# A change to a kernel

A Trainium2 kernel in raw Bass. Each change is traced through the code before it is run; then its result is given, and at the end why.

## The inputs

From the reference program:

~~~python
D_MODEL = 1024
BATCH = 1
SEQ = 256
DEPTH = 1
HEAD_DIM = 64
NSA_HEADS = 8
NSA_KV_GROUPS = 2
NSA_HPG = NSA_HEADS // NSA_KV_GROUPS
NSA_WIDTH = NSA_HEADS * HEAD_DIM
NSA_KV_WIDTH = NSA_KV_GROUPS * HEAD_DIM
CMP_LEN = 32
CMP_STRIDE = 16
CMP_HIDDEN = 2 * HEAD_DIM
SLC_BLOCK = 64
SLC_TOPN = 16
WINDOW = 512
MOBA_HEADS = 8
MOBA_WIDTH = MOBA_HEADS * HEAD_DIM
MOBA_BLOCK = 256
MOBA_TOPK = 3
TOTAL_HEADS = NSA_HEADS + MOBA_HEADS
Q_CHUNK = 32
RMS_EPS = 1e-6
COL_WIDTHS = (NSA_WIDTH, 6 * NSA_KV_WIDTH, 3 * NSA_HEADS, NSA_WIDTH, 3 * MOBA_WIDTH, MOBA_WIDTH, 2 * D_MODEL)
IN_COLS = NSA_WIDTH + 6 * NSA_KV_WIDTH + 3 * NSA_HEADS + NSA_WIDTH + 3 * MOBA_WIDTH + MOBA_WIDTH + 2 * D_MODEL
GRID_W = 64
CTX_LEN = 256
H_A = 8
KV_A = 2
G_A = H_A // KV_A
DH_A = 64
WINDOW_2 = 128
BLOCK = 128
BAND = BLOCK + 2 * WINDOW_2
H_B = 8
NOPE_B = 64
ROPE_B = 32
V_B = 64
Q_RANK = 384
KV_RANK = 256
MLA_SCALE = (NOPE_B + ROPE_B) ** -0.5
W_QA = H_A * DH_A
W_KA = KV_A * DH_A
def setup_inputs(seed=0):
    out = dict(first_inputs(seed))
    for name, value in second_inputs(seed + 1).items():
        if name != "x":
            out[name + "_2"] = value
    return out
def setup_inputs(seed=0):
    import zlib
    import numpy as np
    out = dict(_drawn_inputs(seed))
    spreads = {}
    factors = {'cmp_pe_k': 8.0,
     'ctx_2': 4.127,
     'b_mod_2': 8.0,
     'norm_attn_2': 8.0,
     'norm_ffn_2': 8.0,
     'sink_2': 8.0,
     'q_norm_2': 8.0,
     'kv_norm_2': 8.0,
     'w_q_up_2': 4.202}
    for name, (base, spread) in spreads.items():
        noise = np.random.default_rng([zlib.crc32(name.encode()), seed]).standard_normal(out[name].shape)
        drawn = base * np.exp(spread * noise) if base else spread * noise
        out[name] = __import__('jax').numpy.asarray(drawn.astype(out[name].dtype))
    for name, factor in factors.items():
        out[name] = (out[name] * factor).astype(out[name].dtype)
    return out
~~~

## The kernel

This version passes the check below. Parts that the changes do not touch are left out, as marked.

~~~python
from contextlib import ExitStack
import numpy as np
import concourse.bass as bass
from concourse import mybir
F32 = mybir.dt.float32
F32R = mybir.dt.float32r
ALU = mybir.AluOpType
ACT = mybir.ActivationFunctionType
AX_X = mybir.AxisListType.X
P = 128
S = 256
TOK = S // P
D = 1024
KC = D // P
HD = 64
EPS = 1e-6
FAR = 1e30
# ... lines 18 to 21 left out
CMPW = 16
# ... lines 23 to 30 left out
E = 16
CAP = 32
# ... lines 33 to 35 left out
STREAM = (["W0", "W1", "W2", "W3", "W4", "M0", "WC", "W5", "M1", "W6", "M2", "W7", "M3", "W8", "M4", "W9", "M5",
           "WA", "M6", "W10", "M7", "W11", "M8", "WB", "M9", "C0", "M10", "WO0", "M11", "WO1", "C1", "KU0",
           "X2", "X1", "X0", "QU", "KU1", "OUT0", "OUT1"]
          + [f"{m}{g}.{i}" for g in range(NG) for m in ("G", "U", "D") for i in range(4)])
# ... lines 40 to 42 left out
LATE = {"KU0": 0, "X2": 1, "X1": 0, "X0": 1, "QU": 0, "KU1": 1, "OUT0": 2, "OUT1": 3}
# ... lines 44 to 46 left out
        return EXPERT_CYCLE[(n - N_DENSE) % len(EXPERT_CYCLE)]
    return n % 2 if n < SECOND else LATE.get(STREAM[n], (1, 4, 0)[(n - SECOND) % 3])
BUFFER = [buffer_of(n) for n in range(len(STREAM))]
# ... lines 50 to 56 stand in the diff
         "wa01", "wa11", "gB00", "gB10", "cxT00", "cxT01", "cxT10", "cxT11", "gB01", "gB11",
         "wb00", "wb10", "ck0", "ck1", "wb01", "wb11", "mT00", "mT10", "mT01", "mT11", "modT1",
         "wo00", "cc0", "cc1", "wo10", "clT", "wo01", "wo11", "ckv00", "ckv01", "ckv10", "ckv11", "hT00", "hT01",
         "bG0", "bG1", "modT2", "bF0", "bF1", "hT10", "hT11", "kc0", "kc1", "kc2", "kc3",
# ... lines 61 to 70 left out
LAST_USE = {"W0": "qa1", "W1": "kvs", "W2": "va1", "W3": "qb1", "W4": "kb1", "W5": "vb1", "W6": "za1", "W7": "zb1",
            "W8": "gA10", "W9": "gA11", "W10": "gB10", "W11": "gB11", "WA": "wa11", "WB": "wb11", "WC": "cH",
            "C0": "ck1", "C1": "cc1", "KU0": "ckv11", "WO0": "wo10", "WO1": "wo11", "X2": "xa12", "X1": "xa11",
            "X0": "xa10", "QU": "qu11", "KU1": "xkv11", "OUT0": "ou10", "OUT1": "ou11"}
NSA, WIN, MOBA = range(3)
# ... lines 76 to 78 left out
def schedule():
    out = []
    for name in DENSE:
        for k in range(1, len(SPLIT)):
            if LAST_USE[SPLIT[k - 1]] == name and SPLIT[k] not in SPLIT_AFTER.values():
# ... lines 84 to 87 left out
        if name in SPLIT_AFTER:
            k = SPLIT.index(SPLIT_AFTER[name])
            out.append(("split", (k, sum(i == ("split", (k, q)) for i in out for q in range(4)))))
        if name in MOD_AFTER:
            out.append(("mod", MOD_AFTER[name]))
# ... lines 93 to 110 left out
def build(nc, A, out):
    ctx = ExitStack()
    with ctx:
        def sem(name):
            return ctx.enter_context(nc.semaphore(name))
# ... lines 116 to 130 left out
        tabs = sb("tabs", 4096)
# ... lines 132 to 135 left out
        vc = vvc[:, 1536:6656]
# ... lines 137 to 140 left out
        modr = sb("modr", 1536)
        rope = lat[:, 1792:2176]
        small = sb("small", 1400)
        used = {}
        def view(tensor, start, cols, pattern=None, **sizes):
            v = tensor[:, start:start + cols]
            return v.rearrange(pattern, **sizes) if pattern else v
        def tiny(cols):
            a = used.get("small", 0)
            used["small"] = a + cols
            assert a + cols <= 1400
            return small[:, a:a + cols]
# ... lines 153 to 202 left out
        kvT = view(vc, 0, 512, "p (i s) -> p i s", i=2)
        kv2 = view(vc, 512, 1024, "p (i g s) -> p i g s", i=2, g=2)
        blk = view(vc, 1536, 960, "p (i l n) -> p i l n", i=2, l=LP)
        cE = view(vc, 2496, 256)
        cH = view(vc, 2752, 256)
        hkT = view(vc, 3008, 30)
        hvR = view(vc, 3072, 256, "p (g h n) -> p g h n", g=2, h=4)
        w2k = view(vc, 3328, 128)
        w2v = view(vc, 3456, 64)
        kcD = view(vc, 3520, 32, "p (g n) -> p g n", g=2)
        vcD = view(vc, 3552, 512, "p (g d) -> p g d", g=2)
        cB = view(vc, 4064, 256)
        cM = view(vc, 4320, 256)
        cS = view(vc, 4576, 256)
        cP = view(vc, 512, 512, "p (i h n) -> p i h n", i=4, h=4)
        cPT = view(vc, 1024, 512, "p (i q) -> p i q", i=4)
        pe = view(vc, 4832, 32, "p (i l) -> p i l", i=2)
        spn = sp[:, :].rearrange("p (u b k) -> p u b k", u=2, b=2)
        ptn = pt[:, :].rearrange("p (u b k) -> p u b k", u=2, b=2)
        post = view(vc, 2048, 1024)
        hcT = zz[:, :].rearrange("p (c s) -> p c s", c=KC)
        hfull = hcT
        cn = view(vc, 0, 2048, "p (t d) -> p t d", t=TOK)
# ... lines 226 to 231 left out
        gG = view(vc, 3072, 1024)
        gF = view(vc, 4096, 1024)
        vm = view(vc, 0, 2048, "p (t h d) -> p t h d", t=2 * TOK, h=HB)
# ... lines 235 to 240 left out
        kmT = tabs[:, :].rearrange("p (h s) -> p h s", h=HB)
        wB = view(modr, 0, 1024, "p (t k) -> p t k", t=TOK)
        oT = zz[:, :].rearrange("p (c s) -> p c s", c=KC)
# ... lines 244 to 249 stand in the diff
        oh = view(modr, 0, 1024, "p (t s) -> p t s", t=TOK)
        ohv = view(pt, 0, 1024, "p (t s) -> p t s", t=TOK)
        ohT = view(qk, 4096, 1024, "p (g s) -> p g s", g=NG)
        hE = view(sp, 0, 512)
        hA = view(sp, 512, 512)
        hT = view(sp, 1024, 512)
        yE = view(pt, 0, 1024)
# ... lines 257 to 263 stand in the diff
        kvn = tiny(2)
        sink = tiny(8)
        iota = tiny(CAP)
        wr = tiny(KC * E).rearrange("p (c e) -> p c e", c=KC)
        cc = tiny(2 * KC)
        ccE = tiny(2 * KC)
        csil = tiny(KC * 32).rearrange("p (c v) -> p c v", c=KC)
        gates = tiny(48).rearrange("p (t i) -> p t i", t=TOK)
        ss = tiny(16)
        rs = tiny(16)
        half = tiny(4)
        mx = tiny(8).rearrange("p (u i) -> p u i", u=2)
        nm = tiny(8).rearrange("p (u i) -> p u i", u=2)
        sums = tiny(48).rearrange("p (u i) -> p u i", u=12)
        rc = tiny(48).rearrange("p (u i) -> p u i", u=12)
        cst = tiny(48).rearrange("p (i n) -> p i n", i=3)
        mx2 = tiny(32)
        nm2 = tiny(32)
        sm2 = tiny(32)
        sk2 = tiny(32)
        rc2 = tiny(32)
        scl = tiny(4 * KC).rearrange("p (i c) -> p i c", i=4)
        aff = tiny(32).rearrange("p (t e) -> p t e", t=TOK)
        slt = tiny(32).rearrange("p (t e) -> p t e", t=TOK)
        rst = tiny(8)
        affT = view(pt, 1024, 256)
        work = view(pt, 1280, 256)
        top8 = tiny(8)
# ... lines 292 to 294 left out
        bank = [ctx.enter_context(nc.psum_tensor(f"bank{i}", [P, 512], F32)) for i in range(8)]
        DB = bank[0:2]
        MB = bank[2]
# ... lines 298 to 300 left out
        OB = (VB, MB)
# ... lines 302 to 309 left out
        const_in = sem("const_in")
        nsa_table_in = sem("nsa_table_in")
        moba_table_in = [sem(f"moba_table_in{i}") for i in range(2)]
# ... lines 313 to 320 stand in the diff
        zeroed = sem("zeroed")
        picked = sem("picked")
        kp_zeroed = sem("kp_zeroed")
# ... lines 324 to 335 left out
        mod_kept = sem("mod_kept")
# ... lines 337 to 389 left out
        def D_(name):
            return DB[BANK_OF[name]]
        def filled(eng, name):
            eng.wait_ge(d_ready[BANK_OF[name]], USE_OF[name])
        def kept(eng, name):
            eng.wait_ge(d_free[BANK_OF[name]], USE_OF[name])
# ... lines 396 to 423 left out
        def leave(ins, name):
            ins.then_inc(d_free[BANK_OF[name]], 1)
        def bc(t, n):
            return t.rearrange("p (k n) -> p k n", n=1).to_broadcast([P, t.shape[1], n])
        def over(t, n):
            return t.rearrange("p (n k) -> p n k", n=1).to_broadcast([P, n, t.shape[1]])
# ... lines 430 to 440 left out
        def unit_turned(eng, u, copy):
            eng.wait_ge(u_turn, u + 1)
            if u >= 8:
                eng.wait_ge(u_pv, u // 4 - 1)
            q = u % 2
            return copy(pT[u // 4 % 2][:, u // 2 % 2, :, q * P:(q + 1) * P],
                        TB[u % 2][:, :].rearrange("p (i q) -> p i q", i=4))
        block = ctx.enter_context(nc.Block())
        @block.sync
        def _(eng):
            stream = A["stream"]
            for t in range(TOK):
                eng.dma_start(xn[:, t, :], A["x"][t * P:(t + 1) * P, :]).then_inc(x_in[t], 16)
            for n, name in enumerate(STREAM):
# ... lines 455 to 476 left out
                if name == STREAM[-1]:
                    both = [t_.rearrange("p (e h n) -> p e h n", e=EG, h=2) for t_ in (slot(name), stream[n, :, :])]
                    for h in range(2):
# ... lines 480 to 491 stand in the diff
            eng.wait_ge(out_done, 16 * TOK)
        @block.scalar
        def _(eng):
            act = nc.scalar
            steps = [0]
            def own(ins):
                steps[0] += 1
                ins.then_inc(act_step, 1)
                eng.wait_ge(act_step, steps[0])
            eng.dma_start(ident[:, :], A["ident"]).then_inc(early_in, 16)
            eng.dma_start(gcol, A["norm_pre"]).then_inc(early_in, 16)
            def copy(dst, src, name=None, scale=1.0):
                ins = act.activation(dst, src, ACT.Copy, scale=scale)
                if name:
                    leave(ins, name)
                return ins
# ... lines 508 to 510 left out
                    eng.wait_ge(squares, n_sq[0])
                act.activation(junk, src, ACT.Square, accum_out=ss[:, k:k + 1]).then_inc(squares, 1)
                n_sq[0] += 1
            for t in range(TOK):
# ... lines 515 to 521 stand in the diff
                for dst, name in constants:
                    eng.dma_start(dst, A[name]).then_inc(const_in, 16)
                eng.dma_start(sink, A["sink"].to_broadcast([P, 8])).then_inc(const_in, 16)
            def turned_mod(name, dst, add, mult):
                filled(eng, name)
                t = int(name[-2])
                for c in range(4):
                    k = 4 + c
                    ins = act.activation(dst[:, k, t * P:(t + 1) * P], D_(name)[:, c * P:(c + 1) * P], ACT.Identity,
                                         bias=add[:, k:k + 1], scale=mult[:, k:k + 1])
                leave(ins, name)
            for kind, n in SCHEDULE:
                if kind == "split":
# ... lines 535 to 540 left out
                    copy(quarter(weight_parts, name, q), quarter(slot(name), name, q)).then_inc(split_a, 1)
                elif kind == "score":
                    u = n
                    eng.wait_ge(maxed, u + 1)
                    for b in range(2):
                        for q in range(TOK):
                            k = spn[:, u % 2, b, P * q:P + S * q]
                            ins = act.activation(k, k, ACT.Exp, bias=nm[:, u % 2, 2 * b + q:2 * b + q + 1],
                                                 accum_out=sums[:, u, 2 * b + q:2 * b + q + 1])
                    ins.then_inc(exps, 1)
                elif kind == "turn":
# ... lines 552 to 555 left out
                    copy(ptn[:, u % 2, 0, :], TB[0][:, 0:CAUSAL]).then_inc(turned_a, 1)
                elif kind == "dense":
# ... lines 558 to 567 left out
                    elif name in ("qa0", "qa1", "qb0", "qb1"):
# ... lines 569 to 572 left out
                        dst = qaT if name[1] == "a" else qbT
                        copy(dst[:, 2 * i:2 * i + 2, :], D_(name)[:, :].rearrange("p (j s) -> p j s", j=2), name, HD ** -0.5)
# ... lines 575 to 577 left out
                    elif name in ("va0", "va1"):
# ... lines 579 to 582 left out
                        if t == 1:
                            eng.wait_ge(const_in, 16 * (len(constants) + 1))
                            act.activation(ccE, cc, ACT.Tanh, scale=0.5).then_inc(cond_tanh, 1)
# ... lines 586 to 591 left out
                    elif name in ("za0", "za1", "zb0", "zb1"):
                        filled(eng, name)
                        dst = za if name[1] == "a" else zb
                        act.activation(dst[:, int(name[2]), :], D_(name)[:, :], ACT.Tanh, scale=0.5)\
                           .then_inc(tanhs, 1)
                    elif name[:2] in ("gA", "gB"):
# ... lines 598 to 601 left out
                        leave(act.activation(eg[:, t, 512 * h:512 * h + 512], D_(name)[:, :], ACT.Tanh, scale=0.5), name)
# ... lines 603 to 608 left out
                    elif name == "cP":
                        filled(eng, name)
                        copy(cPT, D_(name)[:, :].rearrange("p (i q) -> p i q", i=4), name)
                    elif name[:3] in ("yaT", "ybT"):
                        filled(eng, name)
                        t = int(name[3])
                        copy((yaT if name[1] == "a" else ybT)[:, :, t * P:(t + 1) * P], D_(name)[:, :].rearrange("p (c s) -> p c s", c=4), None, 0.5)\
                            .then_inc(high_ready, 1)
                    elif name[:2] == "mT":
                        filled(eng, name)
                        t, h = int(name[2]), int(name[3])
                        copy(uhigh[:, 4 * h:4 * h + 4, t * P:(t + 1) * P],
                             D_(name)[:, :].rearrange("p (c s) -> p c s", c=4), None, 0.5).then_inc(high_ready, 1)
                    elif name in ("cxT01", "cxT11"):
                        turned_mod(name, hcT, mc[:, 1, 0:8], scl[:, 1, :])
                    elif name in ("hT01", "hT11"):
                        turned_mod(name, hfull, mc[:, 0, 0:8], scl[:, 0, :])
                        kept(eng, name)
                        t = int(name[2])
                        copy(uhigh[:, 4:8, t * P:(t + 1) * P], hfull[:, 4:8, t * P:(t + 1) * P]).then_inc(high_ready, 1)
                    elif name in ("ck0", "ck1"):
                        filled(eng, name)
                        copy(pc[:, int(name[2]), 0:256], D_(name)[:, 0:256], name)
                    elif name in ("cc0", "cc1"):
                        filled(eng, name)
                        t = int(name[2])
                        copy(pc[:, t, 256:544], D_(name)[:, 0:288], name)
                        kept(eng, name)
                        sum_squares(pc[:, t, 256:512], 6 + t, pt[:, 0:256])
                    elif name[:2] == "wo":
                        filled(eng, name)
                        t, h = int(name[2]), int(name[3])
                        copy(rn[:, t, 512 * h:512 * h + 512], D_(name)[:, :], name)
                        if h == 1:
                            kept(eng, f"wo{t}0")
                            kept(eng, name)
                            sum_squares(rn[:, t, :], 4 + t, sp[:, 0:D])
# ... lines 646 to 656 stand in the diff
                        w = 512 if h < 2 else 416
                        copy(px[:, t, 512 * h:512 * h + w], D_(name)[:, 0:w], name)
                        if h == 1:
# ... lines 660 to 663 left out
                    elif name in ("qwT0", "qwT1"):
                        filled(eng, name)
                        t = int(name[3])
                        copy(qwT[:, :, t * P:(t + 1) * P], D_(name)[:, :].rearrange("p (j s) -> p j s", j=4), name,
                             HD ** -0.5)
                    elif name[:2] == "qu":
# ... lines 670 to 672 left out
                        copy(qcat[:, t, :, :].rearrange("p h d -> p (h d)")[:, 480 * h:480 * h + w], D_(name)[:, 0:w], name)
                    elif name[:3] in ("ckv", "xkv"):
# ... lines 675 to 678 left out
                        copy(kcat[:, tk, 4 * h:4 * h + 4, 0:NOPE], src[:, :, 0:64])
                        leave(copy(vm[:, tk, 4 * h:4 * h + 4, :], src[:, :, 64:128]), name)
                        if name == "ckv11":
                            eng.wait_ge(x1_ready, 2)
                            sum_squares(xn[:, 1, :], 9, sp[:, 0:D])
                    elif name[:2] in ("qm", "kx", "kc") and int(name[2]) % 2 == 0:
                        filled(eng, name)
                        copy(mla_turned(name), D_(name)[0:QK, :].rearrange("p (h s) -> p h s", h=2), name)
            def soften(u):
                eng.wait_ge(u_neg, u + 1)
                if u < 16:
                    act.activation(sp3[:, u % 3, :], sp3[:, u % 3, :], ACT.Exp, bias=nm2[:, u:u + 1],
                                   accum_out=sm2[:, u:u + 1]).then_inc(u_exp, 1)
                    h = (u // 2) % 2 * 4 + u // 4
                    act.activation(sk2[:, u:u + 1], sink[:, h:h + 1], ACT.Exp, bias=nm2[:, u:u + 1]).then_inc(u_sink, 1)
                else:
                    eng.wait_ge(u_turn, u - 2)
                    act.activation(sp3[:, u % 3, :], SB[u % 2][:, :], ACT.Exp, bias=nm2[:, u:u + 1], scale=MLA_SCALE,
                                   accum_out=sm2[:, u:u + 1]).then_inc(u_exp, 1)
            for r in range(36):
                if r < 32:
                    soften(r)
                if 2 <= r < 34 and not vector_turns(r - 2):
                    unit_turned(eng, r - 2, copy).then_inc(u_turned_a, 1)
                if r % 4 == 2 and r >= 10 or r == 35:
                    p = 7 if r == 35 else (r - 10) // 4
                    eng.wait_ge(u_pv, p + 1)
                    copy(oT[:, p, :], OB[p % 2][:, 0:S]).then_inc(u_out, 1)
            def chosen(src, g):
                for c in range(4):
                    ins = act.activation(xs[:, g % 2, c, :], src[:, c * P:(c + 1) * P], ACT.Identity,
                                         bias=mc[:, 0, 24 + c:25 + c], scale=scl[:, 2, c:c + 1])
                return ins
            for name in TAIL:
# ... lines 713 to 716 left out
                elif name in ("rT01", "rT11"):
                    turned_mod(name, uT, mc[:, 0, 24:32], scl[:, 2, :])
                    if name == "rT11":
                        eng.dma_start(nfin, A["norm_final"].to_broadcast([P, D])).then_inc(fin_in, 16)
# ... lines 721 to 726 left out
            for g in range(NG):
# ... lines 728 to 731 left out
                if g == 0:
                    eng.wait_ge(side_turn, 1)
                    copy(ohT[:, 0:2, :], bank[2][:, :].rearrange("p (g s) -> p g s", g=2)).then_inc(side_a, 1)
# ... lines 735 to 738 left out
                copy(hT, bank[0][:, :], scale=0.5).then_inc(e_hT, 1)
# ... lines 740 to 742 left out
                copy(yE[:, 0:512], bank[2][:, :]).then_inc(e_y, 1)
# ... lines 744 to 747 left out
        def _(eng):
# ... lines 749 to 754 left out
            pool.memset(view(vc, 3520, 544), 0.0).then_inc(zeroed, 1)
            eng.wait_ge(zeroed, 1)
            for n, (k, w) in enumerate([(0, 1), (1, 1), (2, 2), (6, 2), (4, 1), (8, 1), (5, 1), (9, 1), (10, 2), (12, 2),
# ... lines 758 to 761 left out
                if n == 1:
                    eng.wait_ge(blocks_ready, 2)
                    pool.memset(view(vc, 512, 512), 0.0).then_inc(zeroed, 1)
# ... lines 765 to 777 left out
        def _(eng):
# ... lines 779 to 823 left out
            def dense(name):
# ... lines 825 to 912 left out
                elif name[:4] == "modT":
                    r = int(name[4])
                    eng.wait_ge(mod_kept, r + 1)
# ... lines 916 to 1017 left out
            def mod_slot(n):
# ... lines 1019 to 1021 left out
                if n % 4 == 0 and n:
                    eng.wait_ge(mod_kept, n // 4)
# ... lines 1024 to 1272 left out
        def _(eng):
# ... lines 1274 to 1277 left out
            def own(ins):
                steps[0] += 1
                ins.then_inc(dve_step, 1)
                eng.wait_ge(dve_step, steps[0])
            def mean_root(k, w, width, n_squares):
                eng.wait_ge(squares, n_squares)
                dve.tensor_scalar(ss[:, k:k + w], ss[:, k:k + w], 1.0 / width, EPS, ALU.mult, ALU.add).then_inc(means, 1)
# ... lines 1285 to 1297 left out
            def normalise(t, k, n_squares, dst=rn):
                mean_root(k + t, 1, D, n_squares)
                dve.tensor_scalar(dst[:, t, :], xn[:, t, :], rs[:, k + t:k + t + 1], None, ALU.mult).then_inc(normed, 1)
            def block1_norm(t):
# ... lines 1302 to 1304 left out
                dve.tensor_tensor(xn[:, t, :], xn[:, t, :], rn[:, t, :], ALU.add).then_inc(x1_ready, 1)
# ... lines 1306 to 1350 left out
            def unit_mask(u):
# ... lines 1352 to 1359 left out
                for b in range(2):
                    h = j + 4 * b if kind != MOBA else 2 * j + b
                    for q in range(TOK):
                        w = P if q == 0 else S
                        src = SB[1 - q][:, b * w:(b + 1) * w]
                        ins = dve.tensor_tensor_reduce(spn[:, u % 2, b, P * q:P * q + w], src,
                                                       table[:, h, P * q:P * q + w], 1.0, -3e38, ALU.add, ALU.max,
# ... lines 1367 to 1370 left out
            def unit_out(u):
                kind, j = UNITS[u]
                eng.wait_ge(pvs, u + 1)
                own(dve.reciprocal(rc[:, u, :], sums[:, u, :]))
                if kind != MOBA:
                    i = 8 * (kind + 1) + j
                    own(dve.tensor_tensor(rc[:, u, :].rearrange("p (b q) -> p b q", b=2),
                                          rc[:, u, :].rearrange("p (b q) -> p b q", b=2),
                                          gates[:, :, i:i + 5:4].rearrange("p q b -> p b q"), ALU.mult))
                for b in range(2):
                    h = j + 4 * b if kind != MOBA else 2 * j + b
                    for q in range(TOK):
                        o = VB[:, 128 * b + 64 * q:128 * b + 64 * q + 64]
                        r = rc[:, u, 2 * b + q:2 * b + q + 1]
                        dst = (ob if kind == MOBA else oa)[:, q, HD * h:HD * h + HD]
                        if kind == WIN:
                            ins = dve.scalar_tensor_tensor(dst, o, r, dst, ALU.mult, ALU.add)
                        else:
                            ins = dve.tensor_scalar(dst, o, r, None, ALU.mult)
                ins.then_inc(outs, 1)
            n_high = [0]
            def low_part(name, dst, high):
                n_high[0] += 1
                eng.wait_ge(high_ready, n_high[0])
                leave(dve.scalar_tensor_tensor(dst, D_(name)[:, :].rearrange("p (c s) -> p c s", c=4), 0.5, high.bitcast(F32),
                                               ALU.mult, ALU.subtract), name)
            for kind, n in SCHEDULE:
# ... lines 1398 to 1410 left out
                    dve.tensor_copy(ptn[:, u % 2, 1, :], TB[1][:, 0:CAUSAL]).then_inc(turned_b, 1)
                elif kind == "pv":
                    unit_out(n)
# ... lines 1414 to 1420 stand in the diff
                    dve.tensor_tensor(mo[:, 2048:3072], mo[:, 2048:3072], zz[:, 0:1024], ALU.mult).then_inc(ya_ready, 1)
                elif kind == "yb":
                    eng.wait_ge(outs, 12)
                    dve.tensor_tensor(mo[:, 3072:4096], mo[:, 3072:4096], zz[:, 1024:2048], ALU.mult).then_inc(yb_ready, 1)
                elif kind == "context":
                    eng.wait_ge(ctx_in, 16)
                    for t in range(TOK):
                        own(dve.tensor_tensor_reduce(pt[:, 0:D], cn[:, t, :], cn[:, t, :], 1.0, 0.0, ALU.mult,
                                                     ALU.add, ss[:, 2 + t:3 + t]))
                    mean_root(2, 2, D, 2)
# ... lines 1431 to 1433 left out
                elif kind == "dense":
                    name = n
                    if name[:2] == "xT":
# ... lines 1437 to 1440 left out
                        if h == 0:
                            own(dve.tensor_tensor(uhigh[:, 0:4, t * P:(t + 1) * P],
# ... lines 1443 to 1453 left out
                        leave(ins, name)
                    elif name == "kvc":
                        filled(eng, name)
                        leave(dve.tensor_copy(kvT, D_(name)[:, :].rearrange("p (i s) -> p i s", i=2)), name)
                    elif name == "kvs":
                        filled(eng, name)
                        spread_keys(name, D_(name)[:, 0:S], ksD)
                        leave(spread_keys(name, D_(name)[:, S:2 * S], kwD), name)
# ... lines 1462 to 1466 left out
                        t, h = int(name[2]), int(name[3])
                        low_part(name, mlow[:, 4 * h:4 * h + 4, t * P:(t + 1) * P], uhigh[:, 4 * h:4 * h + 4, t * P:(t + 1) * P])
                    elif name == "va1":
                        kept(eng, name)
                        own(dve.tensor_scalar(gates, gates, 0.5, 0.5, ALU.mult, ALU.add))
                        eng.wait_ge(kv2_in, 16 * 4)
                        eng.wait_ge(const_in, 16 * 15)
                        for i in range(2):
                            for a in range(2):
                                src = kv2[:, i, :, :].rearrange("p g (n l r) -> p g n l r", l=8, r=2)
                                src = src[:, :, a:a + N_CMP, :, 0].rearrange("p g n l -> p l g n")
                                dst = blk[:, i, 8 * a:8 * a + 8, :].rearrange("p l (g n) -> p l g n", g=2)
                                pos = pe[:, i, 8 * a:8 * a + 8].rearrange("p (l g n) -> p l g n", g=1, n=1)
                                ins = dve.tensor_tensor(dst, src, pos.to_broadcast([P, 8, 2, N_CMP]), ALU.add)
# ... lines 1481 to 1483 left out
                        own(dve.scalar_tensor_tensor(ccE, ccE, 1.0, cc, ALU.add, ALU.mult))
                        dve.tensor_scalar(csil[:, :, 0:2], ccE.rearrange("p (c v) -> p c v", c=KC), 0.5, None, ALU.mult)\
                           .then_inc(cond_ready, 1)
                    elif name in ("kb0", "kb1"):
# ... lines 1488 to 1491 left out
                        leave(dve.tensor_copy(kbD[64:128, 2 * i:2 * i + 2, 1, :], src[64:128]), name)
                    elif name in ("za0", "za1", "zb0", "zb1"):
# ... lines 1494 to 1496 left out
                        leave(dve.scalar_tensor_tensor(z, z, 1.0, D_(name)[:, :], ALU.add, ALU.mult), name)
                    elif name == "cH":
                        eng.wait_ge(c_act, 1)
                        leave(dve.scalar_tensor_tensor(cH[0:30, :], cE[0:30, :], 1.0, D_(name)[0:30, 0:256], ALU.add,
# ... lines 1501 to 1503 left out
                    elif name == "cT":
                        filled(eng, name)
                        dve.tensor_copy(hkT, D_(name)[:, 0:30])
                        for g in range(2):
                            ins = dve.tensor_copy(hvR[:, g, :, 0:15],
                                                  D_(name)[:, 32 + 15 * g:47 + 15 * g].rearrange("p (a n) -> p a n", a=1)
                                                  .to_broadcast([P, 4, 15]))
                        leave(ins, name)
                    elif name == "cK":
# ... lines 1513 to 1519 left out
                        leave(ins, name)
                    elif name == "cS":
                        filled(eng, name)
                        leave(dve.tensor_tensor(cS, D_(name)[:, 0:256], cB, ALU.add), name)
                        kept(eng, name)
                        s3 = cS.rearrange("p (i n) -> p i n", n=CMPW)
                        own(dve.tensor_reduce(cst[:, 0, :], s3, AX_X, ALU.max))
                        dve.tensor_tensor(s3, s3, bc(cst[:, 0, :], CMPW), ALU.subtract).then_inc(c_vec, 1)
                        eng.wait_ge(c_act, 2)
                        own(dve.tensor_tensor(cS, cS, cM, ALU.mult))
                        own(dve.tensor_reduce(cst[:, 0, :], s3, AX_X, ALU.add))
                        own(dve.tensor_scalar(cst[:, 0, :], cst[:, 0, :], 1e-30, None, ALU.max))
                        own(dve.reciprocal(cst[:, 1, :], cst[:, 0, :]))
# ... lines 1533 to 1536 left out
                        own(ins)
                        own(dve.tensor_tensor(s3, s3, bc(cst[:, 0, :], CMPW), ALU.mult))
# ... lines 1539 to 1544 left out
                    elif name in ("cO0", "cO1"):
# ... lines 1546 to 1548 left out
                        leave(dve.tensor_tensor(oa[:, q, :], oa[:, q, :], D_(name)[:, :], ALU.add), name)
                    elif name[:2] == "wa":
# ... lines 1551 to 1553 left out
                        leave(dve.scalar_tensor_tensor(mrow[:, t, 512 * h:512 * h + 512], eg[:, t, 512 * h:512 * h + 512], 1.0,
                                                       D_(name)[:, :], ALU.add, ALU.mult), name)
                    elif name[:2] == "wb":
# ... lines 1557 to 1560 left out
                        leave(dve.scalar_tensor_tensor(e, e, 1.0, D_(name)[:, :], ALU.add, ALU.mult), name)
                        kept(eng, name)
                        m = mrow[:, t, 512 * h:512 * h + 512]
                        dve.tensor_tensor(m, m, e, ALU.add).then_inc(m_ready, 1)
                    elif name[:4] == "modT":
                        r = int(name[4])
                        filled(eng, name)
                        src = D_(name)[:, :].rearrange("p (b j v) -> p v j b", b=4, j=4)
                        for v in range(2):
# ... lines 1570 to 1579 stand in the diff
                            own(ins)
                        if r == 2:
                            own(dve.scalar_tensor_tensor(scl[:, 2, :], mc[:, 0, 32:40], 1.0, nff, ALU.add, ALU.mult))
                    elif name in ("cxT00", "cxT10"):
                        turned_mod(name, hcT, mc[:, 1, 0:8], scl[:, 1, :])
# ... lines 1585 to 1589 left out
                    elif name == "clT":
                        filled(eng, name)
                        for c in range(2):
                            ins = dve.tensor_scalar(lcT[:, c, :], D_(name)[:, c * S:(c + 1) * S], kvn[:, c:c + 1], None, ALU.mult)
                        leave(ins, name)
                        for t in range(TOK):
                            ins = dve.tensor_copy(kcat[:, t, :, NOPE:QK], over(pc[:, t, 512:544], HB))
                        ins.then_inc(cat_ready, 1)
                    elif name[:2] == "wo" and name[3] == "1":
                        t = int(name[2])
# ... lines 1600 to 1611 stand in the diff
                        if h == 0:
                            turned_mod(name, hfull, mc[:, 0, 0:8], scl[:, 0, :])
                            kept(eng, name)
                            own(dve.tensor_copy(uhigh[:, c, q], hfull[:, c, q]))
# ... lines 1616 to 1620 left out
                        if name == "hT01":
# ... lines 1622 to 1626 left out
                    elif name == "kwT":
                        filled(eng, name)
                        eng.wait_ge(kp_zeroed, 1)
                        leave(spread_keys(name, D_(name)[:, :], kP), name)
                        dve.tensor_copy(xv.rearrange("p (t d) -> p t d", t=TOK), px[:, :, VA:VA + P])
                    elif name[:2] in ("lq", "lk"):
                        filled(eng, name)
                        t = int(name[2])
                        dst, w, n_ = (lqT, qn, 3) if name[1] == "q" else (lkT, kvn, 2)
                        leave(dve.tensor_tensor(dst[:, :, t * P:(t + 1) * P],
# ... lines 1637 to 1642 left out
                    elif name[:2] in ("qm", "kx", "kc") and int(name[2]) % 2 == 1:
                        filled(eng, name)
                        leave(dve.tensor_copy(mla_turned(name), D_(name)[0:QK, :].rearrange("p (h s) -> p h s", h=2)),
                              name)
            def unit_max(u):
                q = u % 2
                eng.wait_ge(u_scores, u + 1)
                if u == 0:
                    eng.wait_ge(wmask_in, 16)
                if u < 16:
                    if u >= 3:
                        eng.wait_ge(u_turn, u - 2)
                    ins = dve.tensor_tensor_reduce(sp3[:, u % 3, :], SB[u % 2][:, :], wB[:, q, :], 1.0, -3e38, ALU.add,
# ... lines 1656 to 1667 left out
            def unit_sum(u):
                eng.wait_ge(u_exp, u + 1)
                if u < 16:
                    eng.wait_ge(u_sink, u + 1)
                    dve.tensor_tensor(sm2[:, u:u + 1], sm2[:, u:u + 1], sk2[:, u:u + 1], ALU.add).then_inc(u_summed, 1)
# ... lines 1673 to 1780 left out
def shape_tables():
# ... lines 1782 to 1794 left out
    bias = np.full((P, 2, 4, 2, CMPW), -FAR, np.float32)
# ... lines 1796 to 1805 left out
    def rotary(n):
# ... lines 1807 to 1810 left out
        cos = np.concatenate([c, c], 2).reshape(S, 4 * n)
        sin = np.concatenate([-s, s], 2).reshape(S, 4 * n)
        return [np.concatenate([m[0:P], m[P:S]], 1) for m in (cos, sin)]
    rope = np.concatenate(rotary(16) + rotary(8), 1).astype(np.float32)
    return {
        "ident": np.eye(P, dtype=np.float32), "nsa_table": table(slopes[0::2]), "moba_table": table(slopes[1::2]),
        "cmp_bias": bias.reshape(P, -1), "cmp_mask": mask.reshape(P, -1), "window_mask": win.reshape(P, -1),
        "rope": rope, "iota": np.tile(np.arange(1, CAP + 1, dtype=np.float32), (P, 1)),
    }
def chunks(w):
    return w.reshape(-1, P, w.shape[1]).transpose(1, 0, 2)
def stream_of(a):
    w = a["w_in"][0]
    pair = np.concatenate([np.arange(64) + 64 * h for j in range(4) for h in (j, 4 + j)])
    kv = lambda i: w[:, 512 + 128 * i:640 + 128 * i]
    parts = {"W0": w[:, pair], "W1": np.concatenate([kv(0), kv(1), kv(2), kv(4)], 1),
             "W2": np.concatenate([kv(3), kv(5), w[:, 1280:1304]], 1),
# ... lines 1828 to 1833 left out
    parts |= {"C0": w2[:, 512:768], "C1": np.concatenate([ckv, kr], 1), "X0": w2[:, pair],
              "X1": np.concatenate([w2[:, 512:768], ckv], 1), "X2": np.concatenate([w2[:, 768:1152], kr], 1),
              "WA": a["w_branch_a"][0], "WB": a["w_branch_b"][0], "QU": a["w_q_up_2"][0],
              "KU0": a["w_kv_up_2"][0], "KU1": a["w_kv_up_2"][0]}
    out_rows = np.concatenate([pair, np.arange(512, D)])
# ... lines 1839 to 1841 left out
    flat = {n: chunks(p).reshape(P, -1) for n, p in parts.items()}
    for n, width in WIDTH.items():
        flat[n] = np.pad(chunks(parts[n]), ((0, 0), (0, 0), (0, 512 - width))).reshape(P, -1)
    for n in ("WA", "WB"):
        flat[n] = chunks(parts[n]).reshape(P, 4, 2, 512).transpose(0, 2, 1, 3).reshape(P, -1)
    flat["WC"] = np.concatenate([chunks(a[f"cmp_w1_{k}"][0].reshape(-1, P)).reshape(P, -1) for k in "kv"], 1)
    wm = chunks(a["w_mod_2"][0])
    for n in range(12):
        flat[f"M{n}"] = wm[:, 2 * (n % 4):2 * (n % 4) + 2, 2048 * (n // 4):2048 * (n // 4) + 2048].reshape(P, -1)
    out = np.zeros((len(STREAM), P, SLOT), np.float32)
    for g in range(NG):
        for m, src in (("G", "w_gate_2"), ("U", "w_up_2"), ("D", "w_down_2")):
            e = a[src][0][EG * g:EG * g + EG]
            e = e.reshape(EG, -1, P, e.shape[2]).transpose(2, 0, 1, 3)
            for i in range(4):
                flat[f"{m}{g}.{i}"] = (e[:, :, 2 * i:2 * i + 2] if m != "D" else e[:, :, i]).reshape(P, -1)
    for n, name in enumerate(STREAM):
        out[n, :, :flat[name].shape[1]] = flat[name]
    return out
def host_arrays(a):
# ... lines 1862 to 1872 stand in the diff
    }
def kernel(**inputs):
    import concourse.bacc as bacc
    from concourse.bass_utils import run_bass_kernel_spmd
    a = {k: np.asarray(v) for k, v in inputs.items()}
# ... lines 1878 to 1880 left out
    for name, v in host_arrays(a).items():
        v = np.ascontiguousarray(v)
        arrays[f"in_{name}"] = v
        args[name] = nc.dram_tensor(f"in_{name}", v.shape, mybir.dt.from_np(v.dtype), kind="ExternalInput").ap()
    y = nc.dram_tensor("out_y", (S, D), F32, kind="ExternalOutput").ap()
    build(nc, args, y)
    got = run_bass_kernel_spmd(nc, [arrays], core_ids=[0])
    return got.results[0]["out_y"].reshape(1, S, D)
~~~

## The check

Each version is built for the chip and then run in the instruction-level simulator with its race detector on. The run must end, and the outputs must be finite and agree with the reference within bounds. A version can fail by a data race, a semaphore race, a deadlock, NaN or inf, wrong values, a read of memory that it has not written, or a refusal by the build. The simulator fills memory that was never written with NaN and refuses most reads of bytes that still belong to an earlier tile. The race detector takes semaphore waits and drains, with what follows from them, as order. Queue order serves between TensorE's matmuls and transposes, except in the row-tile case below; on another engine it does not order a compute instruction's write after an earlier compute instruction's read, whatever the distance. It also counts as data races, when nothing orders them, two engines on one PSUM bank and 32-partition quadrant, reads included; two matmuls from different row tiles of one tiling mode into one bank and quadrant; and two Pool instructions in which different Q7 cores both read or both write the same 16 partitions, the cores being counted from each operand's start partition. A wait on an engine's compute instruction covers its earlier compute instructions. Most reads of SBUF or PSUM bytes last written under another tensor's name are refused, padding included.

## Change 1, to the kernel above

~~~diff
--- before.py
+++ after.py
@@ -50,7 +50,7 @@
 TURN = [BUFFER[:n + 1].count(BUFFER[n]) for n in range(len(STREAM))]
 SPLIT = [n for n in STREAM if n in ("WA", "WB", "WO0", "WO1") or n[0] in "WX" and n[1:].isdigit()]
 WIDTH = {"W2": 280, "X2": 416}
-SPLIT_AFTER = {"bG1": "X2", "bF1": "X2", "hT11": "X2", "kc1": "X2"}
+SPLIT_AFTER = {"hT01": "X2", "bG1": "X2", "bF1": "X2", "hT11": "X2"}
 DENSE = ["xT00", "xT01", "xT10", "xT11", "qa0", "qa1", "kvc", "kvs", "va0", "va1",
          "qb0", "qb1", "kb0", "cH", "kb1", "cT", "vb0", "cK", "vb1", "cS", "za0", "za1", "cP", "zb0", "zb1",
          "cO0", "cO1", "gA00", "gA10", "yaT0", "gA01", "yaT1", "gA11", "modT0", "wa00", "ybT0", "wa10", "ybT1",
@@ -244,6 +244,7 @@
         sp3 = sp[:, :].rearrange("p (u k) -> p u k", u=3)
         pT = [view(where, 0, 2048, "p (b i q) -> p b i q", b=2, i=4) for where in (mo, rows)]
         mod = modr[:, :].rearrange("p (r n) -> p r n", r=3)
+        bias = [view(tabs, 3072, 512), view(vc, 3072, 512), view(vc, 3584, 512)]
         pick = view(lat, 0, 512, "p (j q) -> p j q", j=4)
         nfin = gG
         xs = view(tz, 0, 2048, "p (g c s) -> p g c s", g=2, c=KC)
@@ -257,7 +258,6 @@
         gcol = tiny(KC)
         nat = tiny(KC)
         nff = tiny(KC)
-        bmod = tiny(48)
         modc = tiny(96)
         mc = modc.rearrange("p (v q) -> p v q", v=2)
         qn = tiny(3)
@@ -313,8 +313,7 @@
         ctx_in = sem("ctx_in")
         post_in = sem("post_in")
         wmask_in = sem("wmask_in")
-        bg_in = sem("bg_in")
-        bf_in = sem("bf_in")
+        bias_in = [sem(f"bias_in{i}") for i in range(2)]
         fin_in = sem("fin_in")
         out_done = sem("out_done")
         kv2_in = sem("kv2_in")
@@ -480,12 +479,12 @@
                         eng.dma_start(both[0][:, :, h], both[1][:, :, h]).then_inc((slot_in[b], last_in)[h], 16)
                 if name == "W2":
                     eng.dma_start(tabs[:, 0:8 * CAUSAL], A["nsa_table"]).then_inc(nsa_table_in, 16)
+                    eng.dma_start(tabs[:, 3072:3584], A["mod_bias"][:, 0:512]).then_inc(bias_in[0], 16)
                 if name == "W9":
                     kept(eng, "cO1")
                     eng.dma_start(cn, A["ctx"].rearrange("(t p) d -> p t d", p=P)).then_inc(ctx_in, 16)
                     eng.dma_start(post, A["norm_post"].to_broadcast([P, D])).then_inc(post_in, 16)
-                    eng.dma_start(gG, A["b_mod"][:, 2 * D:3 * D].to_broadcast([P, D])).then_inc(bg_in, 16)
-                    eng.dma_start(gF, A["b_mod"][:, 5 * D:6 * D].to_broadcast([P, D])).then_inc(bf_in, 16)
+                    eng.dma_start(gG, A["mod_bias"][:, 512:1536]).then_inc(bias_in[1], 16)
             for t in range(TOK):
                 eng.wait_ge(y_ready, t + 1)
                 eng.dma_start(out[t * P:(t + 1) * P, :], xn[:, t, :]).then_inc(out_done, 16)
@@ -515,7 +514,7 @@
                 eng.wait_ge(x_in[t], 16)
                 sum_squares(xn[:, t, :], t, pt[:, 0:D])
             constants = ((w2k, "w2k"), (w2v, "w2v"), (cB, "cmp_bias"), (cM, "cmp_mask"), (view(vc, 4832, 32), "pe"),
-                         (rope, "rope"), (nat, "norm_attn"), (nff, "norm_ffn"), (bmod, "b_mod_cols"),
+                         (rope, "rope"), (nat, "norm_attn"), (nff, "norm_ffn"),
                          (qn, "q_norm"), (kvn, "kv_norm"), (iota, "iota"), (cc, "cond"),
                          (wr.rearrange("p c e -> p (c e)"), "w_router"))
             def load_constants():
@@ -646,11 +645,13 @@
                             if t == 0:
                                 eng.wait_ge(x1_ready, 1)
                                 sum_squares(xn[:, 0, :], 8, sp[:, 0:D])
-                    elif name == "bF1":
-                        kept(eng, "modT2")
-                        kept(eng, "bG0")
-                        kept(eng, "bG1")
-                        eng.dma_start(modr[:, 0:1024], A["window_mask"]).then_inc(wmask_in, 16)
+                    elif name[:2] in ("bG", "bF"):
+                        filled(eng, name)
+                        h = int(name[2])
+                        copy((gG if name[1] == "G" else gF)[:, 512 * h:512 * h + 512], D_(name)[:, :], name)
+                        if name == "bF1":
+                            kept(eng, "modT2")
+                            eng.dma_start(modr[:, 0:1024], A["window_mask"]).then_inc(wmask_in, 16)
                     elif name[:2] == "xa":
                         filled(eng, name)
                         t, h = int(name[2]), int(name[3])
@@ -1414,7 +1415,8 @@
                 elif kind == "mod":
                     if n % 4 == 3:
                         eng.wait_ge(mod_used, n + 1)
-                        dve.tensor_copy(mod[:, n // 4, :], MB[:, :]).then_inc(mod_kept, 1)
+                        eng.wait_ge(bias_in[min(n // 4, 1)], 16)
+                        dve.tensor_tensor(mod[:, n // 4, :], MB[:, :], bias[n // 4], ALU.add).then_inc(mod_kept, 1)
                 elif kind == "ya":
                     eng.wait_ge(outs, 8)
                     kept(eng, "cO1")
@@ -1570,10 +1572,6 @@
                             ins = dve.tensor_copy(mc[:, v, 16 * r:16 * r + 16].rearrange("p (j b) -> p j b", j=4), src[:, v, :, :])
                         leave(ins, name)
                         kept(eng, name)
-                        for v in range(2):
-                            m = mc[:, v, 16 * r:16 * r + 16]
-                            ins = dve.tensor_tensor(m, m, bmod[:, 16 * r:16 * r + 16], ALU.add)
-                        own(ins)
                         if r == 0:
                             for v in range(2):
                                 ins = dve.scalar_tensor_tensor(scl[:, v, :], mc[:, v, 8:16], 1.0, nat, ALU.add, ALU.mult)
@@ -1600,12 +1598,6 @@
                         block1_norm(t)
                         if t == 0:
                             normalise(0, 8, 6)
-                    elif name[:2] in ("bG", "bF"):
-                        h = int(name[2])
-                        filled(eng, name)
-                        dst = (gG if name[1] == "G" else gF)[:, 512 * h:512 * h + 512]
-                        eng.wait_ge(bg_in if name[1] == "G" else bf_in, 16)
-                        leave(dve.tensor_tensor(dst, D_(name)[:, :], dst, ALU.add), name)
                     elif name[:2] == "hT":
                         t, h = int(name[2]), int(name[3])
                         c, q = slice(4 * h, 4 * h + 4), slice(t * P, (t + 1) * P)
@@ -1862,11 +1854,13 @@
     col = lambda v: np.ascontiguousarray(v.reshape(-1, P).T)
     pe = np.concatenate([a[f"cmp_pe_{k}_"].reshape(LP, P).T for k in "kv"], 1)
     cond = np.stack([col(a["c_2"]), col(a["c_ctx_2"])], 2).reshape(P, -1)
+    mod_bias = np.zeros((4, 32, 3, 512), np.float32)
+    mod_bias[:, 0:2] = a["b_mod_2"][0].reshape(3, 4, 1, 512).transpose(1, 2, 0, 3)
     return {
         "stream": stream_of(a), "x": a["x"][0], "ctx": a["ctx_2"][0],
         "norm_pre": col(a["norm_pre"][0]), "norm_post": a["norm_post"], "norm_attn": col(a["norm_attn_2"][0]),
         "norm_ffn": col(a["norm_ffn_2"][0]), "norm_final": a["norm_final_2"].reshape(1, D),
-        "b_mod": a["b_mod_2"], "b_mod_cols": col(a["b_mod_2"][0]), "q_norm": col(a["q_norm_2"][0]),
+        "mod_bias": mod_bias.reshape(P, -1), "q_norm": col(a["q_norm_2"][0]),
         "kv_norm": col(a["kv_norm_2"][0]), "sink": a["sink_2"], "cond": cond, "pe": pe,
         "w2k": np.concatenate([a["cmp_w2_k"][0]] * 2, 1), "w2v": a["cmp_w2_v"][0],
         "w_router": chunks(a["w_router_2"][0]).reshape(P, -1), **shape_tables(),
~~~

### Trace

1. The hunks in order.
- `SPLIT_AFTER`: the four X2 quarters move from bG1, bF1, hT11, kc1 to hT01, bG1, bF1, hT11.
- New `bias` list: tabs 3072:3584, vc 3072:3584, vc 3584:4096.
- `bmod = tiny(48)` goes, so `small` shrinks by 48 columns.
- Semaphores `bg_in` and `bf_in` go; `bias_in[0..1]` come.
- Sync queue: a DMA into tabs 3072:3584 after W2; after W9 the gG and gF loads become one load of `mod_bias` columns 512:1536 into gG.
- `constants` loses `(bmod, "b_mod_cols")`.
- Scalar: bG and bF names are now evacuated by `copy`, with the window-mask DMA still under bF1.
- Vector: the mod evacuation of `MB` becomes an add with `bias[n // 4]` after a wait; the bmod add under modT goes; the bG/bF branch goes.
- Host: `mod_bias` [128, 1536] replaces `b_mod` and `b_mod_cols`.

2. `SPLIT_AFTER`. Is X2 still split four times? The appended tuple is `("split", (k, q))` with q counting earlier entries, and the dict has four keys with value X2, all in DENSE: hT01, bG1, bF1, hT11. In schedule order that gives q = 0, 1, 2, 3. The quarter copy code is partly left out, and so are the waits on X2's slot. The split now begins earlier, during hT01; whether the slot is filled by then depends on hidden waits in the split branch. Nothing printed shows a failure.

3. `bias` views. tabs has 4096 columns. The table DMA writes `tabs[:, 0:8 * CAUSAL]`. If CAUSAL is 384 (the spn indexing `P * q:P + S * q` ends at 384), the table ends at 3072, just where the bias begins. So the two DMAs after W2 touch disjoint bytes. A later whole-tile user is `kmT`, which belongs to the second block, long after mod 3. vc 3072:4096 equals gG, loaded after `kept(eng, "cO1")` as before, when hvR, w2k, w2v, kcD, vcD and cB are finished with.

4. The `tiny` removal. Does some left-out line still read bmod? The only printed reads are the constants entry and the modT add, and both go. The assertion `a + cols <= 1400` only gets looser.

5. `bias_in`. Mod 3 waits `bias_in[min(0, 1)]` = `bias_in[0]` for 16, mod 7 waits `bias_in[1]`, mod 11 waits `bias_in[min(2, 1)]` = `bias_in[1]` again. Each semaphore is raised by a single DMA, so 16 means all of the data has landed, as the Trainium skill's DMA page says of the full increment.

6. The `constants` tuple needs its count taken. Before: w2k, w2v, cB, cM, pe make 5; rope, nat, nff, bmod make 9; qn, kvn, iota, cc make 13; w_router makes 14. Each is issued as `eng.dma_start(dst, A[name]).then_inc(const_in, 16)`, and sink adds one more: `eng.dma_start(sink, ...).then_inc(const_in, 16)`. The total was 15 DMAs, 240. After: 13 + 1 = 14 DMAs, 224.

7. Who waits on `const_in`? The scalar engine, in the va branch with t == 1: `eng.wait_ge(const_in, 16 * (len(constants) + 1))`. That follows the tuple: 16 * 14 = 224, reachable, so the Tanh into `ccE` runs and `cond_tanh` is raised. The vector engine, in its va1 branch: `eng.wait_ge(const_in, 16 * 15)`. This is a literal, 240, and no hunk touches that line. Before the change it equalled the total exactly.

8. Can anything else lift `const_in` from 224 to 240? The printed increments are those two statements only. A further increment in left-out lines would have made the old total above 240, and the scalar's `len(constants) + 1` and the vector's 15 both treat the loop plus sink as the whole set. The two constants agreed at 240 before and disagree now. So the vector engine stops for good at va1.

9. What depends on it? The lines after the wait build `blk` from `kv2` and `pe`, and further down write `csil` and raise `cond_ready`. The vector's instruction stream is in order, so kb0, kb1, cT, cK, cS and all `d_free` releases that vector gives never come. TensorE needs those banks: a later use of the same DB bank waits on `d_free`. The scalar engine, sync's slot refills and finally `eng.wait_ge(out_done, 16 * TOK)` all stay unmet. The run ends in a hang.

10. Is something met earlier than va1? Order in DENSE: xT00 to xT11, qa0, qa1, kvc, kvs, va0, va1. The only added access before that point is the tabs bias DMA at W2, which is disjoint from the table (step 3) and unread until mod 3. The mod, bG, bF and split changes come well after va1, so none of them runs.

11. Remaining places, briefly. Host: `b_mod_2[0].reshape(3, 4, 1, 512).transpose(1, 2, 0, 3)` has shape (4, 1, 3, 512) and broadcasts into `mod_bias[:, 0:2]` of (4, 2, 3, 512); the reshape gives [128, 1536], and the slices 0:512 and 512:1536 fit their destinations. The new add takes one PSUM input (`MB`) and one SBUF input and writes SBUF fp32, which the PSUM page allows: at most one tensor input from PSUM. Scalar copies from a DB bank to gG and gF are legal too.

12. One later doubt stays open: bG1 writes gG columns 512:1024, which are vc 3584:4096, the very bytes mod 11 reads as `bias[2]`. DENSE puts bG0 and bG1 before modT2, and `MOD_AFTER`, which places mod 11, is left out, as are TensorE's waits for bG. Whether that write is ordered after the read cannot be closed here, but it lies beyond va1 in any case.

13. Weighing: the bias layout and operands hold up, the gG reuse is undecided, and the literal `16 * 15` against 14 remaining DMAs is certain on every schedule and met first. The forecast is that the vector engine waits for ever on `const_in` at 224 and the run never ends.

Verdict before the run: it deadlocks (chance of passing: 3 in 100).

### Result

The version deadlocked.

~~~text
DeadlockException: Deadlock detected!
simulate(): machine quiescent with 53 timeline(s) still parked — deadlock:
  core 0 I-1051: parked on SemWait { wait: SyncWait { sync_type: semaphore, id: 156, ant_name: Some("blocks_ready"), wait_mode: sem_ge_imm, wait_value: Some(2), wait_reg: None }, receive_overhead_ns: 35 }
  core 0 I-1488: parked on SemWait { wait: SyncWait { sync_type: semaphore, id: 145, ant_name: Some("cond_ready"), wait_mode: sem_ge_imm, wait_value: Some(1), wait_reg: None }, receive_overhead_ns: 29 }
[cut]
~~~

## Trying a fix

Steps 6 to 9 found this fault: const_in stops at 224 while vector at va1 waits for 240. The parked waits for blocks_ready 2 and cond_ready 1 follow; the message is cut there. The vector literal must be 14, because constants is local to the scalar function.

~~~diff
--- before.py
+++ after.py
@@ -1473,5 +1473,5 @@
                         own(dve.tensor_scalar(gates, gates, 0.5, 0.5, ALU.mult, ALU.add))
                         eng.wait_ge(kv2_in, 16 * 4)
-                        eng.wait_ge(const_in, 16 * 15)
+                        eng.wait_ge(const_in, 16 * 14)
                         for i in range(2):
                             for a in range(2):
~~~

Thirteen table loads and the sink load give 224, so the vector wait is met only when all have landed, and blocks_ready and cond_ready can follow. The fault may have hidden others: the scalar copy for bG1 overwrites what mod 11 reads as bias[2], and the X2 quarters split earlier. Likely the vector evacuations before bG1 order the first; the second rests on left-out waits. A pass is more likely than not. Chance of passing: 77 in 100.

The patched version passed the check.

The run confirms that 14 increments of 16 satisfy the vector wait, and it found no second fault; the patched version was not run on a chip. The patch cures the fault and gives up neither order nor any part of the change. A computed count would also serve if the tuple stood in the common scope. That the parked `blocks_ready` wait follows rests on left-out increments, and "Likely the vector evacuations before bG1 order the first" rests on left-out waits.

## Why change 1 failed

The deciding rule comes from the code: a threshold above the sum of all increments is never met. Before the change the bmod entry itself protected the vector wait, since 14 entries plus sink made exactly 240. A chip would hang too (not run); the Trainium skill's page on debugging hangs lists an unsatisfiable semaphore wait as a cause.

The trace in hindsight. The trace's forecast of a deadlock was right. Steps 6 to 8 decided it, and both of their totals recount correctly.

Step 1 is false in "`small` shrinks by 48 columns": `small = sb("small", 1400)` is unchanged, and only the columns handed out by `tiny` fall by 48.

Step 4 is false in "The only printed reads are the constants entry and the modT add": the constants entry is a DMA destination, so it writes bmod; the modT add is the only printed read.

Step 10 places the mod work after va1 although `MOD_AFTER` is left out, and step 2 leaves X2's waits hidden; both rest on unprinted lines. Step 3 takes CAUSAL as 384 by inference.

The doubt of step 12, bG1's write over `bias[2]`, stands unchanged in the patched version, so the simulator found no race there. The run does not show which left-out wait orders the two, and nothing was run on a chip.

To carry over. When an entry enters or leaves a list whose loads raise one semaphore, recount every wait on that semaphore on all engines: one computed from the list's length follows the edit, while a literal such as `16 * 15` does not.
